# A change to a kernel

A Trainium2 kernel in raw Bass. Each change is traced through the code before it is run; then its result is given, and at the end why.

## The inputs

From the reference program:

~~~python
D_MODEL = 1024
BATCH = 1
SEQ = 1024
DEPTH = 2
N_MIXERS = 2
EXPAND = 2
D_INNER = EXPAND * D_MODEL
POOL_WINDOWS = (2, 4, 8, 16)
N_POOL_GROUPS = len(POOL_WINDOWS)
POOL_GROUP_DIM = D_INNER // N_POOL_GROUPS
SB_HEADS = 16
SB_QK_DIM = 64
SB_V_DIM = D_INNER // SB_HEADS
SB_QK_WIDTH = SB_HEADS * SB_QK_DIM
Q_BLOCK = 128
RMS_EPS = 1e-6
N_POOL_LAYERS = (DEPTH + 1) // 2
N_SB_LAYERS = DEPTH // 2
DEPTH_2 = 1
CHUNK = 64
N_MIXERS_2 = 3
N_LAYERS_A = len(range(0, DEPTH_2, N_MIXERS_2))
N_LAYERS_B = len(range(1, DEPTH_2, N_MIXERS_2))
N_LAYERS_C = len(range(2, DEPTH_2, N_MIXERS_2))
D_FF = 4 * D_MODEL
CONV_W = 4
GDN_DK = 128
GDN_DV = 128
GDN_HEADS = D_MODEL // GDN_DK
GDN_QK = GDN_HEADS * GDN_DK
GDN_V = GDN_HEADS * GDN_DV
GDN_CONV_CH = 2 * GDN_QK + GDN_V
GDN_IN = GDN_CONV_CH + GDN_V + 2 * GDN_HEADS
S5_GROUP = 16
S5_GROUPS = D_MODEL // S5_GROUP
S5_STATE = 64
M2_INNER = 2 * D_MODEL
M2_HEAD_DIM = 64
M2_HEADS = M2_INNER // M2_HEAD_DIM
M2_GROUPS = 8
def setup_inputs(seed=0):
    out = dict(first_inputs(seed))
    for name, value in second_inputs(seed + 1).items():
        if name != "x":
            out[name + "_2"] = value
    return out
def setup_inputs(seed=0):
    import zlib
    import numpy as np
    out = dict(_drawn_inputs(seed))
    spreads = {}
    factors = {'pool_scale': 4.441,
     'norm_mix_g_2': 3.075,
     'norm_mlp_g_2': 11.326,
     'gdn_o_norm_g_2': 17.82,
     'final_norm_g_2': 7.672}
    for name, (base, spread) in spreads.items():
        noise = np.random.default_rng([zlib.crc32(name.encode()), seed]).standard_normal(out[name].shape)
        drawn = base * np.exp(spread * noise) if base else spread * noise
        out[name] = __import__('jax').numpy.asarray(drawn.astype(out[name].dtype))
    for name, factor in factors.items():
        out[name] = (out[name] * factor).astype(out[name].dtype)
    return out
~~~

## The kernel

This version passes the check below. Parts that the changes do not touch are left out, as marked.

~~~python
from contextlib import ExitStack
import numpy as np
import concourse.bass as bass
from concourse import mybir
from concourse.alu_op_type import AluOpType as ALU
F32 = mybir.dt.float32
F32R = mybir.dt.float32r
ACT = mybir.ActivationFunctionType
P = 128
NT = 1024
D = 1024
KD = D // P
# ... lines 13 to 16 left out
HEADS = 16
GH = 8
NEG = -1.0e30
V_G0, V_G1, V_GF, V_GMIX, V_GMLP, V_GFIN = 0, 8, 16, 24, 32, 40
V_PS, V_CONV, V_ON, V_DT, V_AL, V_RC = 48, 64, 160, 161, 162, 163
NV = 179
# ... lines 23 to 39 left out
def sb_weights():
    w = []
    for h in range(HEADS):
# ... lines 43 to 46 left out
    w += out_group("sb_out", HEADS - 2, 2) * 2
    return w
def gdn_weights():
    w = in_tile("gdn_ab", 0)
    for h in range(GH):
# ... lines 52 to 55 left out
    w += out_group("gdn_out", GH - 2, 2) * 2
# ... lines 57 to 66 left out
PHASES = ("pool", "sb", "gdn", "mlp")
def weight_order(phases=PHASES):
    w = []
    for p in phases:
        w += {"pool": pool_weights, "sb": sb_weights, "gdn": gdn_weights, "mlp": mlp_weights}[p]()
    return w
PE, AC, DV, PO, SP = "pe", "act", "dve", "pool", "sp"
HOP = {(PE, AC): 197, (PE, DV): 196, (PE, PO): 224, (AC, PE): 250, (AC, AC): 150, (AC, DV): 142, (AC, PO): 175,
       (DV, PE): 230, (DV, AC): 125, (DV, DV): 127, (DV, PO): 155, (PO, PE): 149, (PO, AC): 100, (PO, DV): 74, (PO, PO): 112}
class Op:
    def __init__(self, eng, cost, fn, after, key=None, slot=None):
        self.eng, self.cost, self.fn, self.after, self.slot = eng, cost, fn, after, slot
# ... lines 79 to 91 stand in the diff
        live = sorted(self.streams, key=lambda s: s[0])
        for s in live:
            s[2] = next(s[1], None)
        while live:
            best, when, least = None, None, None
            for s in live:
# ... lines 98 to 102 left out
                for k in op.after:
                    p = self.done.get(k)
# ... lines 105 to 107 left out
                    r = p.end + HOP.get((p.eng, op.eng), 0)
# ... lines 109 to 112 left out
            if best is None:
                raise RuntimeError("streams wait for: %s" % [[k for k in s[2].after if k not in self.done][:2]
# ... lines 115 to 125 left out
            if op.eng:
                self.order.append(op)
# ... lines 128 to 133 left out
    def emit(self, nc, ctx):
# ... lines 135 to 140 left out
        for op in self.order:
            eng = engines[op.eng]
            need = {}
            for k in op.after:
                p = self.done[k]
                if p.eng is not None:
                    s, v = p.value
                    need[s] = max(need.get(s, 0), v)
            for s, v in need.items():
                if seen[op.eng].get(s, 0) < v:
# ... lines 151 to 165 left out
def gate(*keys):
    return Op(None, 0, None, list(keys))
# ... lines 168 to 172 left out
def act(out, in_, func, after, key=None, **kw):
    cost = 95 + 0.833 * n_of(out) + 93 * sum(1 for v in kw.values() if not isinstance(v, float))
    return Op(AC, cost, lambda e: e.activation(out, in_, func, **kw), after, key)
def tt(out, a, b, op, after, key=None, eng=DV):
    cost = 70 + 1.04 * n_of(out) if eng == DV else 150 + 2.1 * n_of(out)
    return Op(eng, cost, lambda e: e.tensor_tensor(out, a, b, op), after, key)
def stt(out, a, s, b, op0, op1, after, key=None):
    cost = 70 + 1.04 * n_of(out) + (0 if isinstance(s, float) else 61)
    return Op(DV, cost, lambda e: e.scalar_tensor_tensor(out, a, s, b, op0, op1), after, key)
def ts(out, a, s1, s2, op0, op1, after, key=None, eng=DV):
# ... lines 183 to 186 left out
def fill(out, v, after, key=None, eng=DV):
    return Op(eng, 70 + 0.5 * n_of(out), lambda e: e.memset(out, v), after, key)
def mm(items, after, key=None):
# ... lines 190 to 200 left out
def tr(items, ident, after, key=None):
    def fn(e):
        inst = None
        for out, in_ in items:
            inst = e.transpose(out, in_, ident)
        return inst
    return Op(PE, 109.0 * len(items), fn, after, key)
def dma(out, in_, slot, after, key=None, nbytes=0):
    return Op(SP, nbytes / 360.0, lambda e: e.dma_start(out=out, in_=in_), after, key, slot)
class Kernel:
    def __init__(self, nc, ctx, xT, vecs, wall, phases):
        self.nc, self.ctx, self.q = nc, ctx, Queue()
        self.xT, self.vecs, self.wall = xT, vecs, wall
        self.order = weight_order(phases)
        self.bank = [ctx.enter_context(nc.psum_tensor("bank%d" % i, [P, 512], F32)) for i in range(8)]
        self.readers = {i: [] for i in range(8)}
# ... lines 217 to 219 left out
        sb = self.sb
        self.hT = sb("hT", [P, KD, NT])
# ... lines 222 to 224 left out
        self.wH = sb("wH", [P, NW, 512], F32R)
        self.wL = sb("wL", [P, NW, 512], F32R)
        self.scr = sb("scr", [P, 8, 512])
        self.vec = sb("vec", [P, NV])
# ... lines 229 to 231 left out
    def sb(self, name, shape, dt=F32, ctx=None):
        return (ctx or self.ctx).enter_context(self.nc.sbuf_tensor(name, list(shape), dt))
    def col(self, c):
        return self.vec[:, c:c + 1]
    def s_const(self):
        ident = self.ident
        yield fill(ident[:, :], 0.0, [], ("ident0",), PO)
        yield Op(PO, 300, lambda e: e.affine_select(out=ident[:, :], in_=ident[:, :], compare_op=ALU.not_equal, fill=1.0,
                                                    base=0, pattern=[[-1, P]], channel_multiplier=1),
                 [("ident0",)], ("ident",))
        yield fill(self.ones[:, :], 1.0, [], ("ones",), PO)
    def s_load(self):
        yield dma(self.vec[:, :], self.vecs, "vec", [], ("vec",), 4 * P * NV)
        for th in range(2):
            for k in range(KD):
                c = slice(th * TH, (th + 1) * TH)
                yield dma(self.hT[:, k, c], self.xT[k, :, c], "x%d_%d" % (k, th), [], ("h", "x", k, th), 4 * P * TH)
    def s_wdma(self):
        for r in range((len(self.order) + 1) // 2):
            n = min(2, len(self.order) - 2 * r)
            after = [("wl", e) for e in (2 * (r - NR), 2 * (r - NR) + 1) if e >= 0]
            yield dma(self.wraw[:, r % NR, 0:n, :], self.wall[r, :, 0:n, :], "w%d" % (r % NR), after, ("wraw", r),
                      4 * P * 512 * n)
    def s_wH(self):
        for e in range(len(self.order)):
            after = [("wraw", e // 2)] + ([("wuse", e - NW)] if e >= NW else [])
            yield act(self.wH[:, e % NW, :], self.wraw[:, (e // 2) % NR, e % 2, :], ACT.Copy, after, ("wh", e))
    def s_wL(self):
        for e in range(len(self.order)):
            yield tt(self.wL[:, e % NW, :], self.wraw[:, (e // 2) % NR, e % 2, :], self.wH[:, e % NW, :], ALU.subtract,
                     [("wh", e)], ("wl", e))
# ... lines 263 to 266 left out
    def wblk(self, e, j):
        s = e % NW
        return self.wH[:, s, j * P:(j + 1) * P], self.wL[:, s, j * P:(j + 1) * P]
# ... lines 270 to 273 left out
    def product(self, nbanks, key, read_by, blocks, moving, free=(), also=()):
# ... lines 275 to 278 left out
        n = len(blocks)
        o = self.bank[b][:, :]
        for k0 in range(0, n, 2):
            items, after, keys = [], (list(old) if k0 == 0 else []), []
            for k in range(k0, min(n, k0 + 2)):
                e, j = blocks[k]
# ... lines 285 to 288 left out
            for e in free:
                if max(k for k in range(n) if blocks[k][0] == e) in range(k0, k0 + 2):
                    keys.append(("wuse", e))
# ... lines 292 to 297 left out
    def in_tiles(self, ph, nbanks, tiles):
        ents = [self.take(2) for _ in tiles]
        for th in range(2):
            for (name, read_by), (e0, e1) in zip(tiles, ents):
                blocks = [(e0, j) for j in range(4)] + [(e1, j) for j in range(4)]
                yield from self.product(nbanks, name + (th,), read_by(th), blocks, self.u_of(ph, th),
                                        free=(e0, e1) if th else ())
    def out_tiles(self, nbanks, ph, g, nk, y_of, halves_first=False, used=None):
        per = 4 // nk
        def one(ents, d, th, free, also=()):
# ... lines 308 to 316 left out
        else:
            ents = self.take(KD // per)
            for d in range(KD):
                for th in range(2):
                    last = d % per == per - 1 and th == 1
                    yield from one(ents, d, th, (ents[d // per],) if last else (), used(th) if used and d == KD - 1 else ())
    def s_hadd(self, ph, prev, groups):
        for g in range(groups):
            final = g == groups - 1
            pairs = [(d, th) for th in range(2) for d in range(KD)] if final else \
                    [(d, th) for d in range(KD) for th in range(2)]
            for d, th in pairs:
                yield gate(("op", ph, g, d, th))
                c = slice(th * TH, (th + 1) * TH)
                before = ("h", prev, d, th) if g == 0 else ("ha", ph, g - 1, d, th)
                yield tt(self.hT[:, d, c], self.bank[self.where[("op", ph, g, d, th)]][:, :], self.hT[:, d, c], ALU.add,
                         [("op", ph, g, d, th), before],
                         [("ha", ph, g, d, th)] + ([("h", ph, d, th)] if final else []))
# ... lines 335 to 341 left out
    def norm_scale(self, nm, acc, pb, slot, after, times=None):
# ... lines 343 to 346 left out
        yield mm([(b[:, j:j + 1], acc[:, j * P:(j + 1) * P], self.ones[:, 0:1], True, True) for j in range(4)],
# ... lines 348 to 355 left out
        yield ts(w, w, -1.0 / 8192.0, None, ALU.mult, None, [nm + ("w", 3)], nm + ("inv",))
    def spread(self, pb, w, after, key, read_by):
        b = self.bank[pb]
        old = self.claim(pb, read_by)
        return mm([(b[:, j * P:(j + 1) * P], w[:, j:j + 1].to_broadcast([P, P]), self.ident[:, :], True, True)
                   for j in range(4)], after + old + [("ident",)], key)
    def s_norm(self, ph, th, prev, gcol, out=None):
        scr, hT = self.scr, self.hT
        c = slice(th * TH, (th + 1) * TH)
        nm = ("n", ph, th)
        acc, sq, uu = scr[:, 4 * th, :], scr[:, 4 * th + 1, :], [scr[:, 4 * th + 2, :], scr[:, 4 * th + 3, :]]
        pb = 7 - th
        yield gate(("h", prev, 0, th))
        for k in range(KD):
            yield act(acc if k == 0 else sq, hT[:, k, c], ACT.Square,
                      [("h", prev, k, th)] + ([nm + ("acc", k - 1)] if k > 1 else []), nm + ("sq", k))
            if k:
                yield tt(acc, acc, sq, ALU.add, [nm + ("sq", k), nm + (("acc", k - 1) if k > 1 else ("sq", 0))],
                         nm + ("acc", k))
        yield from self.norm_scale(nm, acc, pb, 8 * th, [nm + ("acc", KD - 1)])
        yield self.spread(pb, self.nst[:, 8 * th, :], [nm + ("inv",)], nm + ("rep",), [nm + ("uu", KD - 1)])
        for k in range(KD + 1):
            if k < KD:
                yield stt(uu[k % 2], hT[:, k, c], self.col(gcol + k), self.bank[pb][:, :], ALU.mult, ALU.mult,
                          [nm + ("rep",), ("vec",)] + ([nm + ("L", k - 2)] if k > 1 else []), nm + ("uu", k))
                if out is not None:
                    yield dma(out[k, :, c], uu[k % 2], "o%d_%d" % (th, k % 2), [nm + ("uu", k)], nm + ("L", k), 4 * P * TH)
                else:
                    yield act(self.uH[:, k, c], uu[k % 2], ACT.Copy, [nm + ("uu", k)], nm + ("H", k))
            if k and out is None:
                yield tt(self.uL[:, k - 1, c], uu[(k - 1) % 2], self.uH[:, k - 1, c], ALU.subtract, [nm + ("H", k - 1)],
                         [nm + ("L", k - 1), ("u", ph, k - 1, th)])
    def s_norm2(self, ph, th, prev, gcol, prev2, gcol2):
        scr, hT = self.scr, self.hT
        c = slice(th * TH, (th + 1) * TH)
        nm, nm2 = ("n", ph, th), ("n2", ph, th)
        acc = [scr[:, 4 * th, :], scr[:, 4 * th + 1, :]]
        sq = [scr[:, 4 * th + 2, :], scr[:, 4 * th + 3, :]]
        uu = sq
        pb = [7 - 2 * th, 6 - 2 * th]
        yield gate(("h", prev, 0, th))
        for k in range(KD):
            for i, n in enumerate((nm, nm2)):
                to = acc[i] if k == 0 else sq[i]
                scale = {"scale": self.col(gcol + k)} if i else {}
                yield act(to, hT[:, k, c], ACT.Square, [("h", prev, k, th), ("vec",)] + ([n + ("acc", k - 1)] if k > 1 else []),
                          n + ("sq", k), **scale)
            for i, n in enumerate((nm, nm2)):
                if k:
                    yield tt(acc[i], acc[i], sq[i], ALU.add, [n + ("sq", k), n + (("acc", k - 1) if k > 1 else ("sq", 0))],
                             n + ("acc", k))
        yield from self.norm_scale(nm, acc[0], pb[0], 8 * th, [nm + ("acc", KD - 1)])
        inv = self.nst[:, 8 * th, :]
        yield self.spread(pb[0], inv, [nm + ("inv",)], nm + ("rep",), [nm + ("x", KD - 1)])
        yield from self.norm_scale(nm2, acc[1], pb[1], 8 * th + 4, [nm2 + ("acc", KD - 1)], (inv, nm + ("inv",)))
        yield self.spread(pb[1], self.nst[:, 8 * th + 4, :], [nm2 + ("inv",)], nm2 + ("rep",), [nm2 + ("uu", KD - 1)])
        for k in range(KD + 1):
            if k < KD:
                yield stt(hT[:, k, c], hT[:, k, c], self.col(gcol + k), self.bank[pb[0]][:, :], ALU.mult, ALU.mult,
                          [nm + ("rep",), nm2 + ("sq", k)], [nm + ("x", k), ("h", prev2, k, th)])
                yield stt(uu[k % 2], hT[:, k, c], self.col(gcol2 + k), self.bank[pb[1]][:, :], ALU.mult, ALU.mult,
                          [nm2 + ("rep",), nm + ("x", k)] + ([nm + ("L", k - 2)] if k > 1 else [nm2 + ("acc", KD - 1)]),
                          nm2 + ("uu", k))
                yield act(self.uH[:, k, c], uu[k % 2], ACT.Copy, [nm2 + ("uu", k)], nm + ("H", k))
            if k:
                yield tt(self.uL[:, k - 1, c], uu[(k - 1) % 2], self.uH[:, k - 1, c], ALU.subtract, [nm + ("H", k - 1)],
                         [nm + ("L", k - 1), ("u", ph, k - 1, th)])
def pool_phase(K, ctx, prev):
    ph, NB = "pool", 4
# ... lines 425 to 430 left out
    flat = K.scr[:, :, :].rearrange("p a b -> p (a b)")
# ... lines 432 to 435 left out
    def main():
        def x_tile(g, f):
            return (("p.px", g, f), lambda th: [("p.xb", g, f, th)])
        for g in range(4):
            if g == 0:
                yield from K.in_tiles(ph, NB, [x_tile(g, 0), x_tile(g, 1)])
                yield from K.in_tiles(ph, NB, [x_tile(g, 2)])
                yield from K.in_tiles(ph, NB, [x_tile(g, 3)])
            else:
                for f in range(4):
                    yield from K.in_tiles(ph, NB, [x_tile(g, f)])
                yield from out(g - 1)
            for f in range(4):
                yield from K.in_tiles(ph, NB, [(("p.pz", g, f), lambda th: [("p.sz", g, f, th)])])
                e, = K.take(1)
                for th in range(2):
                    mov = [(pH[:, i, cs[th]], pL[:, i, cs[th]], [("p.pl", g, i, th)]) for i in range(4)]
                    yield from K.product(NB, ("p.pm", g, f, th), [("p.ym", g, f, th)], [(e, i) for i in range(4)], mov,
                                         free=(e,) if th else (), also=[("p.pmix", g, th)] if f == 3 else [])
        yield from out(3)
# ... lines 456 to 459 left out
    def s_x():
        for i in range(2):
            yield fill(xb[i][:, 0:16], 0.0, [], ("p.pad", i))
        yield gate(("u", ph, KD - 1, 1))
        done = [("u", ph, KD - 1, 0), ("u", ph, KD - 1, 1)]
        for g in range(4):
            w = 2 << g
            for f in range(4):
                b = xb[f % 2]
                for th in range(2):
# ... lines 470 to 472 left out
                    yield gate(("p.px",) + nm)
                    yield act(b[:, t0:t0 + TH], bank[K.where[("p.px",) + nm]][:, :], ACT.Copy,
                              [("p.px",) + nm, ("p.pad", f % 2)] + ([("p.pl",) + before + (1,)] if before[0] >= 0 else []),
                              ("p.xb",) + nm)
                    n = TH + w - 2
                    src, o0, last = b, t0 - (w - 2), ("p.xb",) + nm
                    for s in range(g + 1):
# ... lines 480 to 485 left out
                        yield tt(src[:, 0:n], a, c, ALU.add, [last] + (done if s == 0 else []), ("p.win", s) + nm)
                        last = ("p.win", s) + nm
                    tmp = win[(g + 1) % 2]
                    now = b[:, t0:t0 + TH]
                    yield stt(tmp[:, 0:TH], src[:, 0:TH], 1.0 / w, now, ALU.mult, ALU.subtract, [last], ("p.pm0",) + nm)
                    last = ("p.pm0",) + nm
                    if th == 0:
                        yield tt(src[:, 0:w - 1], src[:, 0:w - 1], K.vec[:, V_RC:V_RC + w - 1], ALU.mult, [last, ("vec",)],
# ... lines 494 to 496 left out
                        last = ("p.pm2",) + nm
                    free = [("p.pmix", g - 1, th)] if g else []
                    yield act(pH[:, f, cs[th]], tmp[:, 0:TH], ACT.Copy, [last] + free, ("p.pH",) + nm)
                    yield tt(pL[:, f, cs[th]], tmp[:, 0:TH], pH[:, f, cs[th]], ALU.subtract, [("p.pH",) + nm], ("p.pl",) + nm)
                    done = [("p.pl",) + nm]
    def s_z():
        yield gate(("u", ph, KD - 1, 1))
        n = 0
        for g in range(4):
            for f in range(4):
                for th in range(2):
                    yield gate(("p.pz", g, f, th))
                    free = [("p.ym",) + zs[n - 3]] if n > 2 else []
                    yield act(sz[n % 3], bank[K.where[("p.pz", g, f, th)]][:, :], ACT.Silu, [("p.pz", g, f, th)] + free,
                              ("p.sz", g, f, th))
                    n += 1
    zs = [(g, f, th) for g in range(4) for f in range(4) for th in range(2)]
    def s_y():
        for n, (g, f, th) in enumerate(zs):
            nm = (g, f, th)
            yield gate(("p.pm",) + nm)
            t = yt[n % 2]
            yield stt(t, bank[K.where[("p.pm",) + nm]][:, :], col(V_PS + 4 * g + f), sz[n % 3], ALU.mult, ALU.mult,
                      [("p.pm",) + nm, ("p.sz",) + nm] + ([("p.y",) + zs[n - 2]] if n > 1 else []), ("p.ym",) + nm)
            free = [("p.yuse", g - 1, th)] if g else []
# ... lines 522 to 532 stand in the diff
    q, bank = K.q, K.bank
    yH = K.sb("myH", [P, 2, 4, NT], F32R, ctx)
    yL = K.sb("myL", [P, 2, 4, NT], F32R, ctx)
    rt, yt = [K.scr[:, i, :] for i in range(3)], [K.scr[:, 3 + i, :] for i in range(3)]
    cs = [slice(0, TH), slice(TH, NT)]
    ys = [(g, f, th) for g in range(NG) for f in range(4) for th in range(2)]
# ... lines 539 to 541 left out
    def out(g):
        def y_of(th):
            return [(yH[:, g % 2, i, cs[th]], yL[:, g % 2, i, cs[th]], [("myl", g, i, th)]) for i in range(4)]
        return K.out_tiles(NB, ph, g, 4, y_of, g == NG - 1, lambda th: [("myuse", g, th)])
    def main():
        for g in range(NG):
            if g == 0:
                yield from K.in_tiles(ph, NB, [tile(0, 0), tile(0, 1)])
            for f in range(2 if g == 0 else 0, 4):
                yield from K.in_tiles(ph, NB, [tile(g, f)])
            if g:
                yield from out(g - 1)
        yield from out(NG - 1)
    def s_y():
        yield gate(("u", ph, KD - 1, 1))
        for n, nm in enumerate(ys):
            g, f, th = nm
            yield gate(("mx",) + nm)
            b = bank[K.where[("mx",) + nm]]
            yield act(rt[n % 3], b[:, :], ACT.Relu, [("mx",) + nm] + ([("my",) + ys[n - 3]] if n > 2 else []), ("mr",) + nm)
            yield stt(yt[n % 3], b[:, :], 0.0, rt[n % 3], ALU.max, ALU.mult,
                      [("mr",) + nm] + ([("myl",) + ys[n - 3]] if n > 2 else []), ("my",) + nm)
            free = [("myuse", g - 2, th)] if g > 1 else []
            H, L = yH[:, g % 2, f, cs[th]], yL[:, g % 2, f, cs[th]]
# ... lines 566 to 574 stand in the diff
    q, bank = K.q, K.bank
    qs = [K.sb("qs%d" % i, [P, NT], F32R, ctx) for i in range(2)]
    ks = [K.sb("ks%d" % i, [P, NT], F32R, ctx) for i in range(2)]
    kl = [K.sb("kl%d" % i, [P, NT], F32R, ctx) for i in range(2)]
# ... lines 579 to 591 left out
    NA = 8
    ab = [K.scr[:, i, :] for i in range(NA)]
# ... lines 594 to 596 left out
    for h in range(HEADS):
# ... lines 598 to 602 left out
    def main():
        def tile(h, part):
            readers = {"qk": lambda th: [("s.kl", h, th)], "v": lambda th: [("s.vt", h, th)], "z": lambda th: [("s.sg", h, th)]}
            return (("s." + part, h), readers[part])
        yield from K.in_tiles(ph, NB, [tile(0, "qk"), tile(0, "v")])
        yield from K.in_tiles(ph, NB, [tile(0, "z")])
        for h in range(1, HEADS):
            yield from K.in_tiles(ph, NB, [tile(h, "qk")])
            yield from K.in_tiles(ph, NB, [tile(h, "v")])
            if h % 2 == 1 and h > 1:
                yield from out(h - 3)
            yield from K.in_tiles(ph, NB, [tile(h, "z")])
        yield from out(HEADS - 2)
    def out(h):
# ... lines 617 to 619 left out
        return K.out_tiles(NB, ph, h // 2, 2, y_of, h == HEADS - 2,
                           lambda th: [("s.yuse", 2 * h + th), ("s.yuse", 2 * (h + 1) + th)])
    def s_const():
        for i in range(2):
            lo = 64 * (1 - i)
            yield Op(DV, 600, lambda e, i=i, lo=lo: e.memset(kl[i][lo:lo + 64, :].bitcast(F32), 0.0), [("h", prev, KD - 1, 1)],
                     ("s.kl0", i))
        yield act(eye[:, :], K.ident[:, :], ACT.Copy, [("ident",), ("h", prev, KD - 1, 1)], ("s.eye",))
        yield fill(yt[0][:, 0:P], NEG, [("h", prev, KD - 1, 1)], ("s.mask0",), PO)
        yield Op(PO, 300, lambda e: e.affine_select(out=yt[0][:, 0:P], in_=yt[0][:, 0:P], compare_op=ALU.is_ge, fill=0.0,
                                                    base=0, pattern=[[1, P]], channel_multiplier=-1),
                 [("s.mask0",)], ("s.mask1",))
        yield act(mask[:, :], yt[0][:, 0:P], ACT.Copy, [("s.mask1",)], ("s.mask",))
    def s_qk():
        yield Op(AC, 1300, lambda e: e.preload_act_table_set("natural_log_exp_and_others"), [("u", ph, 0, 0)])
        for h in range(HEADS):
            for th in range(2):
                yield gate(("s.qk", h, th))
                b, i, c = bank[K.where[("s.qk", h, th)]], h % 2, cs[th]
# ... lines 639 to 641 left out
                yield act(qs[i][Q, c], b[Q, :], ACT.Copy, [("s.qk", h, th)] + free, ("s.qsH", h, th))
# ... lines 643 to 646 left out
    def s_v():
        for h in range(HEADS):
            for th in range(2):
                nm = (h, th)
                yield gate(("s.v",) + nm)
                b, i = bank[K.where[("s.v",) + nm]], h % 2
                before = (h, 0) if th else (h - 1, 1)
                yield act(vt[:, :], b[:, :], ACT.Copy, [("s.v",) + nm] + ([("s.vT",) + before] if before[0] >= 0 else []),
# ... lines 655 to 668 left out
    def s_gate():
# ... lines 670 to 687 left out
    def s_z():
        for n, (h, tb, lo, hi) in enumerate(pieces):
            i, w = h % 2, hi - lo
            yield gate(("s.kl", h, (hi - 1) // TH), ("s.kl", h, tb // 4))
            zb = 2 + n % 3
            o, t = bank[zb], slice(tb * P, (tb + 1) * P)
            old = K.claim(zb, [("s.w", n)])
            items = [(o[:, 0:w], qs[i][:, t], ks[i][:, lo:hi], True, False),
                     (o[:, 0:w], qs[i][:, t], kl[i][:, lo:hi], False, hi <= tb * P)]
            after = [("s.kl", h, (hi - 1) // TH), ("s.kl", h, tb // 4), ("s.eye",), ("s.mask",)]
            if hi > tb * P:
                items.append((o[:, w - P:w], eye[:, :], mask[:, :], False, True))
            last = n + 1 == len(pieces) or pieces[n + 1][0] != h
            yield mm(items, after + old, [("s.s", n)] + ([("s.zlast", h)] if last else []))
    def s_e():
# ... lines 703 to 706 left out
    def s_min():
        for n, (h, tb, lo, hi) in enumerate(pieces):
            a = ab[n % NA][:, 0:hi - lo]
            yield ts(a, a, 1e18, None, MIN, None, [("s.e", n)], ("s.m", n))
    def s_ln():
        for n, (h, tb, lo, hi) in enumerate(pieces):
            a = ab[n % NA][:, 0:hi - lo]
            yield act(a, a, ACT.Ln, [("s.m", n)], ("s.l", n), bias=1.0)
    def s_scan():
        for n, (h, tb, lo, hi) in enumerate(pieces):
            w = hi - lo
            a, z = ab[n % NA], bank[2 + n % 3][:, 0:w]
# ... lines 719 to 727 left out
    def s_a():
        for n, (h, tb, lo, hi) in enumerate(pieces):
            a = ab[n % NA][:, 0:hi - lo]
            yield act(a, a, ACT.Exp, [("s.w", n)], ("s.a", n))
    def s_t():
        m = 0
        for h in range(HEADS):
            for tp in range(4):
                for sp in range(tp, -1, -1):
                    blocks = [(2 * sp, 2 * tp), (2 * sp, 2 * tp + 1)] + ([(2 * sp + 1, 2 * tp)] if sp < tp else []) + \
                             [(2 * sp + 1, 2 * tp + 1)]
                    items, after = [], []
                    for s, tb in blocks:
                        n, = [i for i in of_row[h, tb] if pieces[i][2] <= s * P < pieces[i][3]]
                        items.append((n, s * P - pieces[n][2]))
                        after.append(("s.a", n))
                    yield gate(*after)
                    t = turn()
                    old = K.claim(t, [("s.aL", m)])
                    w = P * len(blocks)
                    yield tr([(bank[t][:, j * P:(j + 1) * P], ab[n % NA][:, o:o + P]) for j, (n, o) in enumerate(items)],
                             K.ident[:, :], after + old + [("ident",)], ("s.at", h, tp, sp))
                    free = [("s.av", m - 2)] if m > 1 else []
                    yield act(aH[m % 2][:, 0:w], bank[t][:, 0:w], ACT.Copy, [("s.at", h, tp, sp)] + free, ("s.aH", m))
                    yield tt(aL[m % 2][:, 0:w], bank[t][:, 0:w], aH[m % 2][:, 0:w], SUB, [("s.aH", m)], ("s.aL", m))
                    m += 1
    def s_av():
        m = 0
        for h in range(HEADS):
            i = h % 2
            for tp in range(4):
                for sp in range(tp, -1, -1):
                    yield gate(("s.aL", m))
# ... lines 761 to 763 left out
                    for k in range(2):
# ... lines 765 to 768 left out
                        first, last = sp == tp and k == 0, sp == 0 and k == 1
                        items += [(o, vH[i][:, s, :], H, first, False), (o, vH[i][:, s, :], L, False, False),
                                  (o, vL[i][:, s, :], H, False, last)]
                    done = [("s.av", m)] + ([("s.avp", h, tp)] if sp == 0 else []) + \
# ... lines 773 to 775 left out
    def s_y():
        for h in range(HEADS):
            for tp in range(4):
                n, t = 2 * h + tp // 2, yt[tp % 2]
                before = ("s.y", h, tp - 2) if tp > 1 else ("s.y", h - 1, tp + 2)
                c = slice((tp % 2) * 256, (tp % 2) * 256 + 256)
                yield tt(t[:, :], bank[7][:, c], sg[n % 3][:, c], MUL,
                         [("s.avp", h, tp), ("s.sg", h, tp // 2)] + ([before] if before[1] >= 0 else [("s.mask",)]), ("s.yt", h, tp))
                H, L = yH[:, n % NY, c], yL[:, n % NY, c]
                free = [("s.yuse", n - NY)] if n >= NY else []
# ... lines 786 to 797 stand in the diff
    ADD, MUL, SUB, MIN, MAX = ALU.add, ALU.mult, ALU.subtract, ALU.min, ALU.max
    AX = mybir.AxisListType.X
    def two(name, shape, dt=F32):
        return [K.sb(name + str(i), shape, dt, ctx) for i in range(2)]
    cb = [K.sb("cb%d" % i, [P, 4 + TH], F32, ctx) for i in range(2)]
# ... lines 803 to 805 left out
    qd, pt, tv = two("qd", [P, 4, P]), two("pt", [P, 4, P]), two("tv", [P, 4, P])
    de, m1 = K.sb("de", [P, 4, P], F32, ctx), K.sb("m1", [P, 4, P], F32, ctx)
    am = K.sb("am", [P, 4, P], F32, ctx)
    at = K.sb("at", [P, 4, P], F32, ctx)
    mt = two("mt", [P, 4, P]) + [at]
# ... lines 811 to 821 left out
    gn, bn, nb = [K.sb(n, [P, 8, GH], F32, ctx) for n in ("g.gn", "bn", "nbn")]
# ... lines 823 to 825 left out
    gd = K.nc.dram_tensor("gd_scratch", [GH, NT], F32).ap()
    ad = K.nc.dram_tensor("ad_scratch", [2, 4, P, 16], F32).ap()
    td = K.nc.dram_tensor("td_scratch", [2, 4, P, 16], F32).ap()
    c0, c1, t0, kr, vr, _, on, yt = [scr[:, i, :] for i in range(8)]
    ident = K.ident[:, :]
    units = [(h, th) for h in range(GH) for th in range(2)]
# ... lines 832 to 841 left out
    def main():
        def tile(h, part):
            return (("g.gx", part, h), lambda th: [("g.gz" if part == 3 else "g.cb", part, h, th)])
        yield from K.in_tiles(ph, NB, [(("g.ab",), lambda th: [("g.abx", th)]), tile(0, 1)])
        for h in range(GH):
            for part in (1, 0, 2, 3):
                if h or part != 1:
                    yield from K.in_tiles(ph, NB, [tile(h, part)])
                if part == 0 and h % 2 == 1 and h > 1:
                    yield from out(h - 3)
        yield from out(GH - 2)
    def out(h):
# ... lines 854 to 856 left out
        return K.out_tiles(NB, ph, h // 2, 2, y_of, h == GH - 2,
                           lambda th: [("g.yuse", 2 * h + th), ("g.yuse", 2 * (h + 1) + th)])
    def s_ab():
        yield ts(half[:, 0:96], K.vec[:, V_CONV:V_CONV + 96], 0.5, None, MUL, None, [("h", prev, KD - 1, 1), ("vec",)], ("g.half0",))
        yield ts(half[:, 96:97], K.col(V_ON), 0.5, None, MUL, None, [("g.half0",)], ("g.half",))
        yield dma(con[:, :], K.levels, "lev", [("h", prev, KD - 1, 1)], ("g.lev",), 4 * P * (4 * P + 64))
        yield act(nea[0:GH, :], K.vec[0:GH, V_AL:V_AL + 1], ACT.Exp, [("g.half0",)], ("g.ea",))
        yield ts(nea[0:GH, :], nea[0:GH, :], -1.0, None, MUL, None, [("g.ea",)], ("g.nea",))
        A, B = slice(0, GH), slice(32, 32 + GH)
        yield gate(("u", ph, KD - 1, 1))
        for th in range(2):
            nm = ("g.ab", th)
            yield gate(nm)
            b = bank[K.where[nm]]
            gb, e, x = scr[:, 3 * th, :], scr[:, 3 * th + 1, :], scr[:, 3 * th + 2, :]
            yield fill(gb, 0.0, [("u", ph, KD - 1, 0), ("u", ph, KD - 1, 1)], nm + (0,))
            yield act(e[A, :], b[A, :], ACT.Exp, [nm, nm + (0,)], nm + (1,), bias=K.vec[A, V_DT:V_DT + 1])
            yield act(gb[B, :], b[B, :], ACT.Exp, [], nm + (2,), scale=-1.0)
            yield ts(x[A, :], b[A, :], K.vec[A, V_DT:V_DT + 1], None, ADD, None, [nm + (2,)], [nm + (3,), ("g.abx", th)])
# ... lines 876 to 898 left out
    def s_conv():
        yield gate(("g.abdone", 1))
        n = 0
        for h in range(GH):
            for part in (1, 0, 2):
                for th in range(2):
# ... lines 905 to 916 left out
                    last = [("g.cb",) + nm] + ([("g.cv",) + seen[n - 2]] if n > 1 else [("g.abdone", 1), ("g.gd", 0), ("g.gd", 1)])
# ... lines 918 to 922 left out
                    if part == 0:
                        to, free = kq[u % 2][:, :, 1, :], [("g.rec", u - 2)] if u > 1 else []
                    elif part == 1:
                        to, free = v4(kr), [("g.kT", u - 1)] if u else []
                    else:
                        to, free = v4(vr), [("g.vT", u - 1)] if u else []
# ... lines 929 to 931 left out
    def s_gate():
        yield gate(("g.abdone", 1))
        for u, (h, th) in enumerate(units):
# ... lines 935 to 940 left out
    def s_head(part):
        name, sq, s0 = ("g.q", scr[:, 5, :], 0) if part == 0 else ("g.k", ksq[:, :], 12)
        for u, (h, th) in enumerate(units):
# ... lines 944 to 969 left out
    def s_v():
        for u, (h, th) in enumerate(units):
# ... lines 972 to 979 left out
    def s_decay():
        yield gate(("g.abdone", 1))
        for u, (h, th) in enumerate(units):
# ... lines 983 to 1002 left out
    def s_a():
        for u, (h, th) in enumerate(units):
# ... lines 1005 to 1014 left out
    def s_pt():
        for u, (h, th) in enumerate(units):
# ... lines 1017 to 1025 left out
    def s_blocks():
        for u, (h, th) in enumerate(units):
# ... lines 1028 to 1051 left out
    def s_expand():
# ... lines 1053 to 1073 left out
    def s_inv():
        for u in range(len(units)):
            for l in range(3):
                yield gate(("g.x", u, l), ("g.mt", u, l))
# ... lines 1078 to 1081 left out
                if l == 2:
# ... lines 1083 to 1085 left out
                    yield tt(tv[u % 2][:, :, :], xx[:, :, 1, :], v4(bank[5][:, :]), SUB,
                             [("g.z", u, l)] + ([("g.rec", u - 2)] if u > 1 else []), ("g.tv", u))
# ... lines 1088 to 1100 left out
    def s_rec():
        b, ob = bank[6], bank[7]
        for u, (h, th) in enumerate(units):
            i, s = u % 2, sm[u % 4]
            for c in range(4):
                n, g = 4 * u + c, 4 * th + c
                S, S2, r, v = st[g % 2], st[(g + 1) % 2], rr[n % 2], vn[n % 2]
                yield gate(("g.tv", u), ("g.kd", u), ("g.qd", u), ("g.pt", u), ("g.vb", u))
# ... lines 1109 to 1113 left out
                yield mm([(b[:, P:2 * P], tv[i][:, c, :], r[:, :] if g else vb[i][:, c, :], True, True)],
                         [("g.tv", u), ("g.r", n) if g else ("g.vb", u)] + ([("g.vn", n - 1)] if n else [("h", prev, KD - 1, 1)]), ("g.vp", n))
# ... lines 1116 to 1124 left out
                items.append((o, pt[i][:, c, :], v[:, :], not g, True))
                old = K.claim(7, [("g.on", u)]) if c == 0 else []
                yield mm(items, [("g.qd", u), ("g.pt", u), ("g.vn", n)] + old, [("g.o", n)] + ([("g.rec", u)] if c == 3 else []))
    def s_o():
        for u, (h, th) in enumerate(units):
# ... lines 1130 to 1132 left out
            was = [("g.oT", u - 1)] if u else [("g.abdone", 1)]
            yield act(on, b[:, :], ACT.Square, [("g.rec", u)] + was, ("g.os", u))
# ... lines 1135 to 1141 left out
            yield gate(("g.on", u), ("g.sg", u), *([("g.y",) + units[u - 1]] if u else []))
            t2 = turn()
            old = K.claim(t2, [("g.yt", u)])
            yield tr([(bank[t2][:, j * P:(j + 1) * P], on[:, j * P:(j + 1) * P]) for j in range(4)], ident,
                     [("g.on", u)] + old, ("g.oT", u))
            yield stt(yt, bank[t2][:, :], half[:, 96:97], sg[u % 2][:, :], MUL, MUL,
                      [("g.oT", u), ("g.sg", u)] + ([("g.y",) + units[u - 1]] if u else [("g.abdone", 1)]), ("g.yt", u))
            free = [("g.yuse", u - NY)] if u >= NY else []
# ... lines 1150 to 1171 stand in the diff
            mains.append({"pool": pool_phase, "sb": sb_phase, "gdn": gdn_phase, "mlp": mlp_phase}[name](K, own, prev))
        prev = name
# ... lines 1174 to 1190 stand in the diff
def lay_out(inputs, phases=PHASES):
    f = {k: np.ascontiguousarray(np.asarray(v)) for k, v in inputs.items()}
    gdn = f["gdn_w_in_2"][0]
    ab = np.zeros((D, P), np.float32)
    ab[:, 0:GH] = gdn[:, 4096:4104]
    ab[:, 32:32 + GH] = gdn[:, 4104:4112]
    sbw = f["sb_w_in"][0]
    cols = []
    for h in range(HEADS):
        qk = [sbw[:, h * 64:(h + 1) * 64], sbw[:, 1024 + h * 64:1024 + (h + 1) * 64]]
        cols += qk if h % 2 == 0 else qk[::-1]
        cols += [sbw[:, 2048 + h * P:2048 + (h + 1) * P], sbw[:, 4096 + h * P:4096 + (h + 1) * P]]
    mats = {"pool_in": f["pool_w_in"][0], "pool_out": f["pool_w_out"][0], "sb_in": np.concatenate(cols, axis=1),
            "sb_out": f["sb_w_out"][0], "gdn_ab": ab, "gdn_in": gdn[:, 0:4096], "gdn_out": f["gdn_w_out_2"][0],
# ... lines 1205 to 1212 left out
    vec = np.zeros((P, NV), np.float32)
    def put(c, a):
        a = a.reshape(-1, P).T
        vec[:, c:c + a.shape[1]] = a
    put(V_G0, f["norm_g"][0])
    put(V_G1, f["norm_g"][1])
    put(V_GF, f["norm_f"])
    put(V_GMIX, f["norm_mix_g_2"][0])
    put(V_GMLP, f["norm_mlp_g_2"][0])
    put(V_GFIN, f["final_norm_g_2"])
# ... lines 1223 to 1225 left out
    vec[:, V_ON] = f["gdn_o_norm_g_2"][0]
    vec[0:GH, V_DT] = f["gdn_dt_bias_2"][0]
    vec[0:GH, V_AL] = f["gdn_a_log_2"][0]
    vec[:, V_RC:V_RC + 16] = np.array([1.0 / (t + 1) for t in range(16)], np.float32)
# ... lines 1230 to 1238 left out
    return xT, vec, wall, lev
def kernel(**inputs):
    from concourse import bacc
    from concourse.bass_utils import run_bass_kernel_spmd
    xT, vec, wall, lev = lay_out(inputs)
    nc = bacc.Bacc("TRN2", target_bir_lowering=False, num_devices=1, dynamic_dma_scratch_size=1024)
    arrays = {"xT_dram": xT, "vec_dram": vec, "wall_dram": wall, "lev_dram": lev}
# ... lines 1246 to 1252 left out
~~~

## The check

Each version is built for the chip and then run in the instruction-level simulator with its race detector on. The run must end, and the outputs must be finite and agree with the reference within bounds. A version can fail by a data race, a semaphore race, a deadlock, NaN or inf, wrong values, a read of memory that it has not written, or a refusal by the build. The simulator fills memory that was never written with NaN and refuses most reads of bytes that still belong to an earlier tile.

## Change 1, to the kernel above

~~~diff
--- before.py
+++ after.py
@@ -79,13 +79,16 @@
         self.keys = key if isinstance(key, list) else [] if key is None else [key]
         self.end = self.value = None
         self.waited = False
+URGENT = {"gdn.rec": 50, "gdn.blocks": 50, "gdn.expand": 100, "gdn.a": 1200, "gdn.pt": 50, "gdn.ab": 100, "gdn.k": 50,
+          "gdn.v": 50, "sb.hadd": 300, "sb.const": 800, "sb.qk": 50, "sb.min": 400, "sb.a": 200, "sb.e": 200, "sb.gate": 400,
+          "sb.y": 50, "pool.hadd": 400, "mlp.hadd": 150, "out.norm1": 100}
 class Queue:
     def __init__(self):
         self.streams = []
         self.done = {}
         self.order = []
-    def stream(self, gen, rank=0, urgency=0):
-        self.streams.append([rank, gen, None, urgency])
+    def stream(self, name, gen, rank=0):
+        self.streams.append([rank, gen, None, URGENT.get(name, 0)])
     def run(self):
         free = {e: 0.0 for e in (PE, AC, DV, PO, SP)}
         bus = 0.0
@@ -522,11 +525,11 @@
             yield act(yH[:, f, cs[th]], t, ACT.Copy, [("p.ym",) + nm] + free, ("p.yH",) + nm)
             yield tt(yL[:, f, cs[th]], t, yH[:, f, cs[th]], ALU.subtract, [("p.yH",) + nm], ("p.y",) + nm)
     for th in range(2):
-        q.stream(K.s_norm(ph, th, prev, V_G0), 0)
-    q.stream(s_x(), 1)
-    q.stream(s_z(), 1)
-    q.stream(s_y(), 1)
-    q.stream(K.s_hadd(ph, prev, 4), 1)
+        q.stream("pool.norm%d" % th, K.s_norm(ph, th, prev, V_G0), 0)
+    q.stream("pool.x", s_x(), 1)
+    q.stream("pool.z", s_z(), 1)
+    q.stream("pool.y", s_y(), 1)
+    q.stream("pool.hadd", K.s_hadd(ph, prev, 4), 1)
     return main()
 def mlp_phase(K, ctx, prev):
     ph, NB, NG = "mlp", 4, 8
@@ -566,9 +569,9 @@
             yield act(H, yt[n % 3], ACT.Copy, [("my",) + nm] + free, ("myH",) + nm)
             yield tt(L, yt[n % 3], H, ALU.subtract, [("myH",) + nm], ("myl",) + nm)
     for th in range(2):
-        q.stream(K.s_norm(ph, th, prev, V_GMLP), 0)
-    q.stream(s_y(), 1)
-    q.stream(K.s_hadd(ph, prev, NG), 1)
+        q.stream("mlp.norm%d" % th, K.s_norm(ph, th, prev, V_GMLP), 0)
+    q.stream("mlp.y", s_y(), 1)
+    q.stream("mlp.hadd", K.s_hadd(ph, prev, NG), 1)
     return main()
 def sb_phase(K, ctx, prev):
     ph, NB = "sb", 2
@@ -786,12 +789,12 @@
                 yield act(H, t[:, :], ACT.Copy, [("s.yt", h, tp)] + free, ("s.yH", h, tp))
                 yield tt(L, t[:, :], H, SUB, [("s.yH", h, tp)], ("s.y", h, tp))
     for th in range(2):
-        q.stream(K.s_norm(ph, th, prev, V_G1), 0)
-    for s in (s_const, s_qk, s_v, s_gate, s_z, s_e, s_min, s_ln, s_scan, s_a, s_t, s_av, s_y):
-        q.stream(s(), 1)
-    q.stream(K.s_hadd(ph, prev, HEADS // 2), 1)
+        q.stream("sb.norm%d" % th, K.s_norm(ph, th, prev, V_G1), 0)
+    for name, s in (("const", s_const), ("qk", s_qk), ("v", s_v), ("gate", s_gate), ("z", s_z), ("e", s_e), ("min", s_min),
+                    ("ln", s_ln), ("scan", s_scan), ("a", s_a), ("t", s_t), ("av", s_av), ("y", s_y)):
+        q.stream("sb." + name, s(), 1)
+    q.stream("sb.hadd", K.s_hadd(ph, prev, HEADS // 2), 1)
     return main()
-U = [0] * 14
 def gdn_phase(K, ctx, prev):
     ph, NB, NY = "gdn", 2, 4
     q, bank, scr = K.q, K.bank, K.scr
@@ -1150,22 +1153,22 @@
             yield act(yH[:, u % NY, :], yt, ACT.Copy, [("g.yt", u)] + free, ("g.yH", u))
             yield tt(yL[:, u % NY, :], yt, yH[:, u % NY, :], SUB, [("g.yH", u)], ("g.y", h, th))
     for th in range(2):
-        q.stream(K.s_norm2(ph, th, prev, V_GF, "f", V_GMIX), 0)
-    for s, rank, urgency in ((s_rec, 1, U[0]), (s_inv, 1, U[1]), (s_blocks, 1, U[2]), (s_expand, 1, U[3]), (s_a, 1, U[4]),
-                             (s_pt, 1, U[5]), (s_o, 1, U[6]), (s_ab, 1, U[7]), (lambda: s_head(1), 1, U[8]),
-                             (lambda: s_head(0), 1, U[9]), (s_v, 1, U[10]), (s_decay, 1, U[11]), (s_conv, 1, U[12]), (s_gate, 1, U[13])):
-        q.stream(s(), rank, urgency)
-    q.stream(K.s_hadd(ph, "f", GH // 2), 1)
+        q.stream("gdn.norm%d" % th, K.s_norm2(ph, th, prev, V_GF, "f", V_GMIX), 0)
+    for name, s in (("rec", s_rec), ("inv", s_inv), ("blocks", s_blocks), ("expand", s_expand), ("a", s_a), ("pt", s_pt), ("o", s_o),
+                    ("ab", s_ab), ("k", lambda: s_head(1)), ("q", lambda: s_head(0)), ("v", s_v), ("decay", s_decay),
+                    ("conv", s_conv), ("gate", s_gate)):
+        q.stream("gdn." + name, s(), 1)
+    q.stream("gdn.hadd", K.s_hadd(ph, "f", GH // 2), 1)
     return main()
 def program(nc, ctx, xT, vecs, wall, levels, outT, phases=PHASES, final=True):
     K = Kernel(nc, ctx, xT, vecs, wall, phases)
     K.levels = levels
     q = K.q
-    q.stream(K.s_const(), -1)
-    q.stream(K.s_load(), -1)
-    q.stream(K.s_wdma(), 3)
-    q.stream(K.s_wH(), 3)
-    q.stream(K.s_wL(), 3)
+    q.stream("const", K.s_const(), -1)
+    q.stream("load", K.s_load(), -1)
+    q.stream("wdma", K.s_wdma(), 3)
+    q.stream("wH", K.s_wH(), 3)
+    q.stream("wL", K.s_wL(), 3)
     mains, prev = [], "x"
     for name in phases:
         with ExitStack() as own:
@@ -1174,17 +1177,17 @@
     def main():
         for m in mains:
             yield from m
-    q.stream(main(), 2)
+    q.stream("main", main(), 2)
     if final:
         for th in range(2):
-            q.stream(K.s_norm("out", th, prev, V_GFIN, outT), 0)
+            q.stream("out.norm%d" % th, K.s_norm("out", th, prev, V_GFIN, outT), 0)
     else:
         def s_dump():
             for th in range(2):
                 for k in range(KD):
                     c = slice(th * TH, (th + 1) * TH)
                     yield dma(outT[k, :, c], K.hT[:, k, c], "d%d_%d" % (k, th), [("h", prev, k, th)], None, 4 * P * TH)
-        q.stream(s_dump(), 0)
+        q.stream("dump", s_dump(), 0)
     q.run()
     q.emit(nc, ctx)
     return q
~~~

### Trace

1. The hunks in diff order.
 - Hunk 1: adds the table `URGENT`. `stream(self, name, gen, rank=0)` now stores `[rank, gen, None, URGENT.get(name, 0)]`.
 - Hunk 2, pool: names on five streams, with 400 for `pool.hadd`.
 - Hunk 3, mlp: names on four streams, with 150 for `mlp.hadd`.
 - Hunk 4, sb: names on norms, thirteen streams and hadd; `U` is removed.
 - Hunk 5, gdn: names replace the `U[i]` urgencies. The five base streams in `program` also get names.
 - Hunk 6: names for `main`, `out.norm%d` and `dump`.
 - No tile, bank formula, operand, `after` list, key or semaphore slot changes. The issue order per engine can change.

2. Does every call fit the new signature? The old call was `(gen, rank, urgency)`; the new one is `(name, gen, rank)`. In sb the loop unpacks `name, s` and passes `"sb." + name, s(), 1`. In gdn the lambdas `s_head(1)` and `s_head(0)` become `k` and `q`, called once each. The list still has four members in the same positions, so `key=lambda s: s[0]`, `s[1]` and `s[2]` read as before. The gdn tuple had fourteen streams and has fourteen now, in the same order. No printed line still names `U`. This closes.

3. What values change? `U = [0] * 14` made every gdn urgency 0, and all other streams used the default 0. Now sb gets 800 for `const`, 400 for `min` and `gate`, 300 for `hadd`, 200 for `a` and `e`, and 50 for `qk` and `y`. gdn gets 1200 for `a` and 100 for `expand` and `ab`. The lines that use `s[3]` are left out (98 to 112). The effect is therefore taken as a choice among ready operations.

4. Can a new order deadlock the engines? The scheduler looks up `p = self.done.get(k)` for each key, and `emit` reads `p = self.done[k]` and `p.value` while walking `self.order`. A placed operation therefore has its producers placed earlier in one total order. An engine waits only for semaphore values belonging to earlier entries of that order. For any urgency this order is acyclic, so the emitted program has no waiting cycle. If streams got stuck at build time, `raise RuntimeError("streams wait for: ...` would fire; step 5 tests that.

5. Can bank claims block each other in a new order? A generator claims when it is advanced, so claim order can shift among streams that share `turn()`.
 - sb `s_t` first yields `gate(*after)`, then `t = turn()`, then `K.claim(t, [("s.aL", m)])`. The transpose has its data ready when it claims. Its readers are the next two operations of the same stream, held only by `("s.av", m - 2)`.
 - gdn `s_o` gates on `g.on`, `g.sg` and the previous `g.y` before claiming for `g.yt`.
 - sb `s_z` uses bank `2 + n % 3` from one stream only: n=0 bank 2, n=1 bank 3, n=3 bank 2 again. Its order cannot shift.
 - `s_rec` claims bank 7 at `c == 0`, its own claims again from one stream, beside those of the th 0 norms.
 - The claims of `s_t` and `s_o` come after gates on their data, so there the claimant mainly awaits earlier readers. The `turn()` bodies are left out.

6. Does an empty `after` rely on order? `yield act(gb[B, :], b[B, :], ACT.Exp, [], nm + (2,), scale=-1.0)` has no waits. The preceding operation in the same generator is an ACT operation waiting on `[nm, nm + (0,)]`. Operations of one generator stay in order, and both are on ScalarE, whose queue the Trainium skill's PSUM page calls strict FIFO. Another stream's operation placed between them does not undo the wait already passed. The fill of `gb` and the PSUM write precede it. This closes.

7. Could `const` at 800 write phase-local memory too early? `kl[i]`, `eye` and `yt[0]` may reuse pool bytes. Each write waits on `("h", prev, KD - 1, 1)`, the last element of `s_hadd`'s final pairs. Urgency cannot pass that key. The first `s_y` write of `yt` waits on `("s.mask",)`, and the mask matmul waits on `s.eye` and `s.mask`. This closes.

8. Can an earlier hadd release the next norm while `scr` is still used? For mlp, `rt[0]` is `scr` slot 0 and `yt[0]` slot 3; n=63 uses both. `out.norm0` writes slot 0 after `("h", "mlp", 0, 0)`. `main` puts mx(7,3) before all of `out(6)`, then `out(7)`. The key needs op(7,0,0), which follows sixteen products of `out(6)` on PE, while of the PE products my(63) directly needs only mx(7,3,1). With urgency 150 the hadd cannot pass a reader that became ready so much earlier.

9. The same question for pool and sb is tighter. In pool the final `out(3)` needs `p.y(3,i,0)`, and a hadd at 400 might go on DVE before `p.y(3,3,1)`. If `yt` lies in `scr`, `sb.norm0` writing slot 0 would have no printed wait on it. The placement of `yt` is in lines 432 to 435, left out. In sb, `ab` fills all eight `scr` slots, with tb 4 to 7 of head 15 in them. gdn's norm waits for `("h", "sb", 0, 0)`; the waits of the final output half sit in lines 617 to 619 and 308 to 316, left out. If order alone protected these bytes, the seven transposing groups of tp 2 and 3 would trail far behind the first hadd already at urgency 0. So a dependency in those lines is the likelier protection for sb. Pool stays open as a possible race.

10. Do semaphores by slot stay ordered? The DMA slots `w0`.., `x%d_%d` and `o%d_%d` are each used by one stream in program order, with `("wl", e)` guarding reuse of the `w` slots and `("L", k - 2)` that of the `o` slots. No added increment or clear exists. Values and rounding do not depend on issue order, since each accumulation chain keeps its keys.

11. Forecast: the change is a reordering under explicit keys, so a pass is expected. The riskiest new access is the next phase's norm writing `scr` after a hurried hadd. In mlp it is closed by `yield from out(g - 1)` standing before `out(NG - 1)`. In pool it rests on left-out lines, which leaves a data race as the main alternative.

Verdict before the run: it passes the check (chance of passing: 77 in 100).

### Result

The version failed with a data race.

~~~text
RaceCondition: Single-core race (core 0)
WRITE(scr) without proper synchronization with prior op READ(scr) which is PE instruction #7818, but this WRITE is only synchronized with PE instructions through #7817.
Prior Instruction I-15824 :  PE Matmult wait:S[s_dve]>=2047 out=[dt.float32@bank5_set:[[512, 128], [1, 128]]] in=[dt.float32@ident_set:[[128, 128], [1, 128]], dt.float32@scr_set+512:[[4096, 128], [1, 128]]] start_tensor_calc=True stop_tensor_calc=True is_transpose=True tile_size=(128, 128) tile_position=(0, 0) 
Current Instruction I-15844 : ACT Activation out=[dt.float32@scr_set+512:[[4096, 128], [1, 512]]] in=[dt.float32@hT_set:[[8192, 128], [1, 512]], 0, dt.float32@vec_set+16:[[179, 128], [1, 1]], 0] func=ActivationFunctionType.Square  update:S[s_act]++1
~~~

## Trying a fix

Step 9 named this sb route but judged it likely protected. The prior operation, PE #7818, is an `s_t` transpose reading `scr` slot 1 (+512) into bank5. The current ACT Square reads `hT` block 0 with `vec` column 16, `V_GF`: it is `s_norm2`, th 0, k 0, writing `acc[1]`, and is ordered only through #7817. Its key `("h", "sb", 0, 0)` needs the first half of the outputs; head 15's tp 2 and 3 transposes feed only the second half. `"sb.hadd": 300` and the other sb entries of `URGENT` let that Square come earlier. The write needs a wait implying that the old phase has left `scr`. `("h", prev, 0, 1)` needs the second-half results, hence those readers. The gdn and mlp exits have the same gap, so both norms take the key.

~~~diff
--- before.py
+++ after.py
@@ -369,8 +369,8 @@
         acc, sq, uu = scr[:, 4 * th, :], scr[:, 4 * th + 1, :], [scr[:, 4 * th + 2, :], scr[:, 4 * th + 3, :]]
         pb = 7 - th
-        yield gate(("h", prev, 0, th))
+        yield gate(("h", prev, 0, 1))
         for k in range(KD):
             yield act(acc if k == 0 else sq, hT[:, k, c], ACT.Square,
-                      [("h", prev, k, th)] + ([nm + ("acc", k - 1)] if k > 1 else []), nm + ("sq", k))
+                      [("h", prev, k, th), ("h", prev, 0, 1)] + ([nm + ("acc", k - 1)] if k > 1 else []), nm + ("sq", k))
             if k:
                 yield tt(acc, acc, sq, ALU.add, [nm + ("sq", k), nm + (("acc", k - 1) if k > 1 else ("sq", 0))],
@@ -397,10 +397,11 @@
         uu = sq
         pb = [7 - 2 * th, 6 - 2 * th]
-        yield gate(("h", prev, 0, th))
+        yield gate(("h", prev, 0, 1))
         for k in range(KD):
             for i, n in enumerate((nm, nm2)):
                 to = acc[i] if k == 0 else sq[i]
                 scale = {"scale": self.col(gcol + k)} if i else {}
-                yield act(to, hT[:, k, c], ACT.Square, [("h", prev, k, th), ("vec",)] + ([n + ("acc", k - 1)] if k > 1 else []),
+                yield act(to, hT[:, k, c], ACT.Square,
+                          [("h", prev, k, th), ("h", prev, 0, 1), ("vec",)] + ([n + ("acc", k - 1)] if k > 1 else []),
                           n + ("sq", k), **scale)
             for i, n in enumerate((nm, nm2)):
~~~

The first ACT writes of each norm but pool's now follow a second-half hadd, whose products need the last transposes and `y` values; the norm's later `scr` writes follow those Squares. `URGENT` stays whole. The hadd never waits for the next norm, so no cycle arises, and no space is added. Both halves of a norm now start together, which shifts bank claims. A bank or phase-local race in left-out lines, hidden so far, is the remaining risk. Chance of passing: 85 in 100.

The patched version passed the check.

The pass confirms that waiting on `("h", prev, 0, 1)` clears the reported race; the patched version was not run on a chip. It cures the fault but adds more order than needed: half 0 of every norm now waits for block 0 of the second half's output, although what it must follow is only the last readers of `scr`, and the first norm also waits for an `x` load it does not use. No run tested the pool, gdn and mlp exits alone, and whether pool has a gap rests on left-out lines. That `("h", prev, 0, 1)` implies the last `scr` readers rests partly on left-out lines too, the `y_of` bodies and 308 to 316; the pass bears it out for the reported pair.

## Why change 1 failed

The rule comes from the message: a write must be ordered after every earlier read of its bytes, on whatever engine. Before the change, zero urgencies likely left an `s_t` copy, which waits on `s.at`, ahead of the Square on ACT; that was order by luck, with no key. The Trainium skill's architecture page calls unsynchronised concurrent access to the same memory a real hazard, so a chip could transpose squares (not run).

The trace in hindsight. Step 9 reached the place, then set the race aside because the seven groups of tp 2 and 3 "would trail far behind the first hadd already at urgency 0", so a dependency was "the likelier protection for sb". The printed `after` list of the Square has no key for a `scr` reader, and the printed `n, t = 2 * h + tp // 2, yt[tp % 2]` together with `h == HEADS - 2` passed as `halves_first` points to half 0 of the last output group finishing without tp 2, which the message bears out. A pass at urgency 0 could rest on ACT's order alone.

Step 8 made the same mistake with mlp: it closed on how early a reader becomes ready, not on a key. Step 11 named the right kind of access, the next norm writing `scr` after a hurried hadd, but called it closed in mlp and left it open only in pool. No run shows a pool, gdn or mlp race; the patched version orders those exits too, by the same key. The signature, deadlock and constant checks in steps 2, 4 and 7 stand. Step 1 miscounts pool: with the two norms counted as in mlp's four, it names six streams, not five; nothing rests on that.

To carry over. When a change alters scheduling priorities over a shared scratch buffer, check that every reuse is ordered after the last readers of those bytes under any priorities, by a key or a chain of keys; a key for one half of the result need not cover readers working on the other half, and a pass under the old order does not show such a key exists.
